# A change to a kernel

A Trainium2 kernel in raw Bass. Each change is traced through the code before it is run; then its result is given, and at the end why.

## The inputs

From the reference program:

~~~python
D_MODEL = 1024
BATCH = 1
SEQ = 256
DEPTH = 1
D_MIX = D_MODEL
D_CONV = D_MIX // 2
CONV_GROUPS = 8
D_GLA = D_MIX - D_CONV
GLA_HEADS = 4
HEAD_V = D_GLA // GLA_HEADS
HEAD_K = HEAD_V // 2
D_GLA_K = GLA_HEADS * HEAD_K
GATE_RANK = 16
GATE_NORMALIZER = 16.0
CHUNK = 64
D_FF = 2816
CONV_WIDTH = 3
EPS = 1e-6
SPLIT_SIZES = (D_CONV, D_CONV, D_CONV,
               D_GLA_K, D_GLA_K, D_GLA, D_GLA,
               GATE_RANK, GATE_RANK)
D_IN = sum(SPLIT_SIZES)
QBLK = 128
P_DIM = 256
MLA_HEADS = 8
Q_LORA = 256
KV_LORA = 128
NOPE_D = 64
ROPE_D = 32
V_D = 64
ROPE_THETA = 10000.0
ML_HEADS = 4
ML_HD = 128
ML_W = ML_HEADS * ML_HD
CONV_K = 4
MIX_W = MLA_HEADS * V_D + ML_W
IN_W = Q_LORA + KV_LORA + ROPE_D + ML_W + ML_W + ML_HEADS + ML_HEADS
N_GROUPS = 4
EXPERTS_PER_GROUP = 8
N_EXPERTS = N_GROUPS * EXPERTS_PER_GROUP
TOP_K = 2
D_EXPERT = 256
MOE_BLK = 128
_drawn_inputs = setup_inputs
def setup_inputs(seed=0):
    out = dict(first_inputs(seed))
    for name, value in second_inputs(seed + 1).items():
        if name != "x":
            out[name + "_2"] = value
    return out
def setup_inputs(seed=0):
    import zlib
    import numpy as np
    out = dict(_drawn_inputs(seed))
    spreads = {}
    factors = {'gate_bias_fwd': 2.871,
     'gate_bias_bwd': 2.804,
     'q_norm_g_2': 8.0,
     'kv_norm_g_2': 7.984,
     'conv_b_2': 3.882,
     'b_igate_2': 64.0,
     'mh_norm_g_2': 13.791,
     'ml_skip_2': 24.863,
     'b_router_group_2': 64.0,
     'b_router_expert_2': 42.057,
     'norm_ple_g_2': 64.0,
     'norm_ffn_g_2': 6.189}
    for name, (base, spread) in spreads.items():
        noise = np.random.default_rng([zlib.crc32(name.encode()), seed]).standard_normal(out[name].shape)
        drawn = base * np.exp(spread * noise) if base else spread * noise
        out[name] = jnp.asarray(drawn.astype(out[name].dtype))
    for name, factor in factors.items():
        out[name] = (out[name] * factor).astype(out[name].dtype)
    return out
~~~

## The kernel

This version passes the check below. Parts that the changes do not touch are left out, as marked.

~~~python
from contextlib import ExitStack
import numpy as np
import concourse.bass as bass
from concourse import mybir
F32 = mybir.dt.float32
F32R = mybir.dt.float32r
BF16 = mybir.dt.bfloat16
I32 = mybir.dt.int32
ALU = mybir.AluOpType
ACT = mybir.ActivationFunctionType
AX = mybir.AxisListType.X
P = 128
SEQ = 256
TB = SEQ // P
D = 1024
KD = D // P
# ... lines 17 to 19 left out
CH = 64
# ... lines 21 to 50 left out
def build(nc, a, out):
    with ExitStack() as ctx:
        sems = {}
        STEPS = {
# ... lines 55 to 61 stand in the diff
                         ("pw_done", 4), ("half_back", 1)),
            "act_mix1": (("lr_ready", 1), ("q_ready", 1), ("ln_ready", 1), ("k_ready", 1), ("v_ready", 2),
# ... lines 64 to 68 left out
                         ("floor_ready", 1), ("raw_ready", 3), ("wexp_ready", 1), ("raw_late", 3), ("wexp_late", 3),
                         ("mv_ready", 2), ("e_ready", 6), ("pT_ready", 1), ("ple_turned", 2)),
# ... lines 71 to 84 stand in the diff
                          ("pw_ready", 4)),
        }
        shared = {}
        for group, steps in STEPS.items():
            base = 0
            for step, count in steps:
                shared[step] = (group, base)
                base += count
        def at(name, n):
            return n + shared[name][1] if name in shared else n
        def sig(name):
            name = shared[name][0] if name in shared else name
            if name not in sems:
                sems[name] = ctx.enter_context(nc.semaphore(name))
            return sems[name]
        def sb(name, shape, dt=F32):
            return ctx.enter_context(nc.sbuf_tensor(name, shape, dt))
        ps = ctx.enter_context(nc.psum_tensor("ps", [P, 8, 512], F32))
        x_tok = sb("x_tok", [P, TB, D])
        hh_at = -(-nc.sbuf_base // 32) * 32
        hh = sb("hh", [P, 2 * TB * D])
        hn = hh[:, 0:TB * D].rearrange("p (b d) -> p b d", b=TB)
        hT = hh[:, TB * D:2 * TB * D].rearrange("p (k t) -> p k t", k=KD)
# ... lines 108 to 124 left out
        stat = sb("stat", [P, 64])
        small = sb("small", [P, 48])
        cw = sb("cw", [P, 132])[:]
        arena_at = -(-nc.sbuf_base // 32) * 32
        NAR = 19072 - (arena_at // 4 + 19072) % 8
        arena = sb("arena", [P, NAR])
# ... lines 131 to 133 left out
        def rounded(name, base, word, n):
            return nc.alloc_sbuf_tensor_at(name, [P, n], F32R, offset=base + 4 * word).ap()
# ... lines 136 to 140 left out
        off = [0]
        def take(n):
            o = off[0]
            off[0] += n
            assert off[0] <= NAR, off
            return arena[:, o:o + n]
        def v3(t, a_):
            return t.rearrange("p (a b) -> p a b", a=a_)
# ... lines 149 to 182 left out
        h1 = [v3(rounded("h1_high", junk_at, 0, 2 * D), KD), v3(rounded("h1_low", hh_at, 0, 2 * D), KD)]
        y1 = [v3(rounded("y1_high", arena_at, NAR - UNIT, 2 * D), KD), v3(rounded("y1_low", hh_at, 2 * D, 2 * D), KD)]
        off[0] = 0
        iot0 = take(SEQ + CAP + 1)
        iot = iot0[:, 1:]
        ustrict = take(P)
# ... lines 189 to 192 left out
        quarter = v3(take(32), 2)
        pos = take(2)
        off[0] += -off[0] % 8
# ... lines 196 to 204 stand in the diff
        PTOK = off[0] - 512
        frow3 = tmpP.rearrange("p a b c -> p (a b c)")[0:44, 0:3 * P].rearrange("r (t c) -> r t c", t=3)
        FRONT = NAR - 4 * UNIT
        assert off[0] <= FRONT
        off[0] = FRONT
# ... lines 210 to 213 left out
        KEEP = off[0]
        assert (arena_at // 4 + KEEP) % 8 == 0
        w_up_parts = rounded("w_up_parts", arena_at, KEEP, 8192).rearrange("p (c part k n) -> p c part k n", c=4, part=2, k=KD)
        w_up_hl = [w_up_parts[:, :, part] for part in range(2)]
        uact_hl = [v4(t, 2, 2) for t in split_pair("uact", arena_at, KEEP + 8192, 1024)]
        hT_hl = [v3(t, KD) for t in split_pair("hT", W_at, 0, 2048)]
# ... lines 220 to 222 left out
        off[0] = KEEP
        csq = take(256)
        nmax, rsum = (v3(take(16), TB) for _ in range(2))
        off[0] += 16
        off[0] += 208
# ... lines 228 to 237 left out
        kTa = v3(take(2048), A_HEADS)
        assert off[0] <= KEEP + UNIT
# ... lines 240 to 246 stand in the diff
        off[0] = KEEP + 2 * UNIT
        szT = v3(take(1024), 4)
# ... lines 249 to 251 left out
        assert off[0] <= NAR
        off[0] = FRONT
        qTa = v3(take(2048), A_HEADS)
        v2 = v4(take(TB * A_HEADS * (VD + 1)), TB, A_HEADS)
        gat = v3(take(3 * 256), 3)
        assert off[0] <= KEEP
# ... lines 258 to 262 left out
        SA = ((0, 0, 4, 4), (1, 0, 2, 6), (1, 2, 2, 7), (0, 4, 4, 5), (1, 4, 2, 0), (1, 6, 2, 1))
        ST = ((0, 0, 2), (0, 2, 2), (1, 0, 4), (0, 4, 2), (0, 6, 2), (1, 4, 4))
        ST_BANK = (3, 7, 0, 1, 3, 7)
        PV = ((0, 0, 4), (0, 1, 5), (1, 0, 6), (1, 1, 7))
# ... lines 267 to 285 left out
        off[0] = ROUTE
# ... lines 287 to 339 left out
        def par_c(name, i, n=1):
            c = col[name] + i
            return par[:, c:c + n]
# ... lines 343 to 384 left out
        OUT_PARTS = ((0, 0, 512, 5), (1, 0, 512, 7), (0, 512, 1024, 4), (1, 512, 768, 6), (1, 768, 1024, 0))
# ... lines 386 to 405 left out
        KV_AT = (((5, 0), (1, 0), (5, 256)), ((0, 0), (6, 0), (0, 256)))
# ... lines 407 to 410 left out
        def _(sp):
# ... lines 412 to 523 left out
            for b, half, name, count in ((0, 1, "out_half", 1), (0, 0, "out_half", 2), (1, 0, "out_ready", 1), (1, 1, "out_half", 3)):
                sp.wait_ge(sig(name), count)
                o = slice(512 * half, 512 * half + 512)
                sp.dma_start(out[0, b * P:(b + 1) * P, o], hn[:, b, o]).then_inc(sig("stored"), 16)
            sp.wait_ge(sig("stored"), 64)
        @block.gpsimd
        def _(pool):
# ... lines 531 to 542 left out
            pool.affine_select(out=mask2[:, 0, :], in_=mask2[:, 0, :], compare_op=ALU.is_ge, fill=0.0, base=0,
                               pattern=[[1, P]], channel_multiplier=-1).then_inc(sig("mask_cut"), 1)
            pool.affine_select(out=mask2[:, 1, :], in_=mask2[:, 1, :], compare_op=ALU.is_ge, fill=0.0, base=0,
                               pattern=[[-1, P]], channel_multiplier=1).then_inc(sig("mask_cut"), 1)
            pool.wait_ge(sig("mask_cut"), 2)
            pool.affine_select(out=mask2[:, :, 0:CH], in_=mask2[:, :, 0:CH], compare_op=ALU.is_ge, fill=0.0,
                               base=CH - 1, pattern=[[0, 2], [0, CH]], channel_multiplier=-1).then_inc(sig("mask_cut"), 1)
            pool.affine_select(out=mask2[:, :, CH:P], in_=mask2[:, :, CH:P], compare_op=ALU.is_ge, fill=0.0,
                               base=-CH, pattern=[[0, 2], [0, CH]], channel_multiplier=1).then_inc(sig("mask_cut"), 1)
            pool.wait_ge(sig("dense_high"), 1)
            pool.tensor_tensor(piece(panel_hl(0)[1], 0, 0), piece(panel(0), 0, 0),
                               piece(panel_hl(0)[0], 0, 0).bitcast(F32), ALU.subtract).then_inc(sig("q_low"), 1)
# ... lines 555 to 561 stand in the diff
            for i in range(ROPE // 2):
                inv = float(np.float32(1.0) / np.float32(np.float32(THETA) ** (np.float32(2 * i) / np.float32(ROPE))))
                pool.memset(invf[:, i:i + 1], inv).then_inc(sig("cleared2"), 1)
                n += 1
                pool.wait_ge(sig("cleared2"), n)
# ... lines 567 to 585 stand in the diff
            pool.memset(mrow[0:1, P:3 * P], NEG).then_inc(sig("mask_built"), 1)
            pool.wait_ge(sig("down_high"), 2 * (NPAIR - 1) + 1)
            pool.tensor_tensor(last_dn[1][0], DN[0][:, 0], last_dn[0][0].bitcast(F32), ALU.subtract).then_inc(sig("last_low"), 1)
            pool.wait_ge(sig("last_low"), at("last_low", 1))
            pool.wait_ge(sig("mlp_done"), 1)
            pool.memset(xmT[:, :, 0:3], 0.0).then_inc(sig("edges_ready"), 1)
# ... lines 592 to 598 stand in the diff
                o = (slice(None), slice(2 * q, 2 * q + 2))
                pool.wait_ge(sig("dense_high"), 32 + 8 + n + 1)
                pool.tensor_tensor(wo_low[h][o], PAN[4 + h][o], wo_part(h, q).bitcast(F32), ALU.subtract).then_inc(sig("dense_rest"), 1)
# ... lines 602 to 610 left out
            pool.tensor_tensor(xcT[:], xcT[:], par_c("ml_skip_2", 0, 4).unsqueeze(2).broadcast_to([P, 4, SEQ]), ALU.mult)                .then_inc(sig("gates_folded"), 1)
            pool.tensor_tensor(szT[:], szT[:], par_c("mh_norm_g_2", 0, 4).unsqueeze(2).broadcast_to([P, 4, SEQ]), ALU.mult)                .then_inc(sig("gates_folded"), 1)
# ... lines 613 to 622 left out
            for b in range(TB):
                pool.wait_ge(sig("std_ready"), 2 * 4 + b + 1)
                pool.tensor_scalar(stat[:, 16 + b:17 + b], stat[:, 16 + b:17 + b], EPS, None, ALU.add).then_inc(sig("step_clear"), 1)
                pool.wait_ge(sig("step_clear"), 4 + b)
                pool.tensor_tensor(stat[:, 18 + b:19 + b], stat[:, 16 + b:17 + b], minus_half, ALU.pow).then_inc(sig("rple_ready"), 1)
            for b in range(TB):
                pool.wait_ge(sig("sum_ready"), b + 1)
                pool.tensor_tensor(stat[:, 22 + b:23 + b], small[:, 38 + b:39 + b], minus_half, ALU.pow).then_inc(sig("ms_ready"), 1)
        @block.scalar
        def _(act):
# ... lines 633 to 650 left out
            def hand_over(r, b):
                n = 2 * r + b
                for h in range(2):
# ... lines 654 to 657 left out
                    act.activation(junk[:, 512 * h:512 * h + 512], ps[:, 4 + 2 * b + h, :], ACT.Square, scale=D ** -0.5,
                                   accum_out=stat[:, 60 + h:61 + h]).then_inc(sig("ysq_ready"), 1)
                if n == 3:
                    act.wait_ge(sig("am_done"), at("am_done", 1))
# ... lines 662 to 664 left out
                act.activation(stat[:, 42 + 4 * r + b:43 + 4 * r + b], stat[:, 40 + 4 * r + b:41 + 4 * r + b], ACT.Sqrt,
                               bias=stat[:, 61:62]).then_inc(sig("ystd_ready"), 1)
                c = 4 * (r + 1) + b
                for h in range(2):
                    act.wait_ge(sig("xh_ready"), 2 * n + h + 1)
                    act.activation(junk[:, 512 * h:512 * h + 512], x_tok[:, b, 512 * h:512 * h + 512], ACT.Square, scale=D ** -0.5,
                                   accum_out=stat[:, 62 + h:63 + h]).then_inc(sig("xhsq_ready"), 1)
                act.wait_ge(sig("xms_ready"), n + 1)
                act.wait_ge(sig("xhsq_ready"), 2 * n + 2)
                act.activation(stat[:, c + 2:c + 3], stat[:, c:c + 1], ACT.Sqrt, bias=stat[:, 63:64]).then_inc(sig("std_ready"), 1)
                act.wait_ge(sig("rstd_ready"), n + 1)
                act.mul(hn[:, b, 512:D], x_tok[:, b, 512:D], stat[:, c + 2:c + 3]).then_inc(sig("hn_half"), 1)
            def round_h(j):
                b, h = divmod(j, 2)
                act.wait_ge(sig("hT_ready"), 4 + j + 1)
                o = (slice(None), slice(4 * h, 4 * h + 4), slice(b * P, b * P + P))
                act.copy(hT_hl[0][o], hT[o]).then_inc(sig("hT_high"), 1)
# ... lines 682 to 911 left out
            def exp_scores(n):
                b, h, heads, bank = SA[n]
# ... lines 914 to 988 left out
            def last_weight():
                act.wait_ge(sig("moe_done"), 2)
                act.dma_start(gbc[:], a["final_norm_g_2"].rearrange("(a n) -> a n", a=1).broadcast_to([P, D])).then_inc(sig("gbc_landed"), 16)
# ... lines 992 to 999 left out
            def turned_ple(j):
                b, h = divmod(j, 2)
                act.wait_ge(sig("hT_done"), 4 * 4 + TURN_ORDER.index(j) + 1)
# ... lines 1003 to 1006 left out
            def round_hp(j):
                b, h = divmod(j, 2)
                o = (slice(None), slice(4 * h, 4 * h + 4), slice(b * P, b * P + P))
                if j % 2:
                    act.wait_ge(sig("hT_ready"), 4 * 4 - 1 + TURN_ORDER.index(j) + 1)
                else:
                    act.wait_ge(sig("ple_turned"), at("ple_turned", j // 2 + 1))
                act.copy(hpT[0][o], hT[o]).then_inc(sig("y1_high"), 1)
            def gated(n):
                b, lo, hi, bank = OUT_PARTS[n]
                act.wait_ge(sig("rple_ready"), b + 1)
                act.wait_ge(sig("pg_done"), n + 1)
                act.activation(sgate[:, b, lo:hi], ps[:, bank, 0:hi - lo], ACT.Sigmoid, scale=stat[:, 18 + b:19 + b]).then_inc(sig("sgate_ready"), 1)
# ... lines 1020 to 1025 left out
            def squares_ple(b):
# ... lines 1027 to 1029 left out
                act.activation((junk[:], hn[:, 0, :])[b], x_tok[:, b, :], ACT.Square, scale=D ** -0.5,
                               accum_out=stat[:, 16 + b:17 + b]).then_inc(sig("std_ready"), 1)
            def scaled(b, half):
# ... lines 1033 to 1035 left out
                act.activation(hn[o], hn[o], ACT.Copy, scale=stat[:, 22 + b:23 + b]).then_inc(sig("out_half"), 1)
# ... lines 1037 to 1039 left out
            act.copy(x_tok[:, 1, 0:512], ps[:, 6, :]).then_inc(sig("xs_ready"), 1)
# ... lines 1041 to 1068 left out
        def _(dve):
# ... lines 1070 to 1073 left out
            def normed(b):
                std = stat[:, 2 + b:3 + b]
                dve.wait_ge(sig("std_ready"), b + 1)
                link(dve.reciprocal(std, std))
                dve.tensor_scalar(hn[:, b, :], x_tok[:, b, :], std, None, ALU.mult).then_inc(sig("hn_ready"), 1)
# ... lines 1079 to 1082 left out
            for j in range(4):
                b, h = divmod(j, 2)
                dve.wait_ge(sig("hT_done"), j + 1)
                dve.tensor_tensor(hT[:, 4 * h:4 * h + 4, b * P:(b + 1) * P], ps[:, j, :].rearrange("p (k t) -> p k t", k=4),
                                  par_c("norm_mix_pre", 4 * h, 4).unsqueeze(2).broadcast_to([P, 4, P]),
                                  ALU.mult).then_inc(sig("hT_ready"), 1)
# ... lines 1089 to 1094 stand in the diff
            def hand_over(r, gain):
                dve.wait_ge(sig("gbc_landed"), 16 * (r + 1))
                for b in range(TB):
                    n = 2 * r + b
                    dve.wait_ge(sig("y_done"), n + 1)
                    for h in (1, 0):
                        if h == 0:
                            dve.wait_ge(sig("ysq_ready"), 2 * n + 1)
                            dve.tensor_scalar(stat[:, 40 + 4 * r + b:41 + 4 * r + b], stat[:, 60:61], EPS, None,
                                              ALU.add).then_inc(sig("yms_ready"), 1)
# ... lines 1105 to 1111 stand in the diff
                    link(dve.reciprocal(ry, ry))
                    dve.wait_ge(sig("yg_ready"), 2 * n + 2)
                    for h in range(2):
                        o = (slice(None), b, slice(512 * h, 512 * h + 512))
                        dve.scalar_tensor_tensor(x_tok[o], hn[o], ry, x_tok[o], ALU.mult, ALU.add).then_inc(sig("xh_ready"), 1)
# ... lines 1117 to 1119 left out
                    dve.wait_ge(sig("xhsq_ready"), 2 * n + 1)
                    dve.tensor_scalar(stat[:, c:c + 1], stat[:, 62:63], EPS, None, ALU.add).then_inc(sig("xms_ready"), 1)
# ... lines 1122 to 1129 stand in the diff
                        for j in (2 * b, 2 * b + 1):
                            lower_h(j)
                if r == 1:
                    turn_out(r + 1, gain, 2)
                    turn_out(r + 1, gain, 3)
            def lower_h(j):
# ... lines 1136 to 1138 left out
                dve.tensor_tensor(hT_hl[1][o], hT[o], hT_hl[0][o].bitcast(F32), ALU.subtract).then_inc(sig("hT_low"), 1)
            for j in range(4):
# ... lines 1141 to 1143 left out
                dve.tensor_tensor(h1[1][o], hT[o], h1[0][o].bitcast(F32), ALU.subtract).then_inc(sig("h1_low"), 1)
            def remainder(n, chunks=range(4)):
                for c in chunks:
                    dve.wait_ge(sig("dense_high"), 4 * n + c + 1)
                    dve.tensor_tensor(piece(panel_hl(n)[1], n, c), piece(panel(n), n, c),
                                      piece(panel_hl(n)[0], n, c).bitcast(F32), ALU.subtract).then_inc(sig("dense_low"), 1)
# ... lines 1150 to 1159 left out
            for d, name in enumerate(("gate_bias_fwd", "gate_bias_bwd")):
                dve.wait_ge(sig("pre_done"), at("pre_done", d + 1))
                dve.tensor_tensor(v3(zz[:, d, :], 2), v3(ps[:, 4 + d, :], 2),
                                  par_c(name, 0, 2).unsqueeze(2).broadcast_to([P, 2, SEQ]), ALU.add).then_inc(sig("z_ready"), 1)
# ... lines 1164 to 1173 left out
            dve.tensor_tensor(v3(tmp[:, 0, :], 8), totf[:, 0:8].unsqueeze(2).broadcast_to([P, 8, CH]),
                              v3(cum[:, 0, :], 8), ALU.subtract).then_inc(sig("rest_half"), 1)
            link(dve.tensor_tensor(tmp[:, 1, :], cum[:, 1, :], la[:, 1, :], ALU.subtract))
            dve.tensor_tensor(v3(cum[:, 1, :], 8), totf[:, 8:16].unsqueeze(2).broadcast_to([P, 8, CH]),
                              v3(tmp[:, 1, :], 8), ALU.subtract).then_inc(sig("cum_ready"), 1)
# ... lines 1179 to 1205 left out
            for k in range(3):
                dve.wait_ge(sig("kv_done"), at("kv_done", 3))
                for d in range(2):
                    bank, o = KV_AT[d][k]
# ... lines 1210 to 1253 left out
            for b in range(TB):
                o = (slice(None), slice(4, 8), slice(b * P, b * P + P))
                dve.wait_ge(sig("y1_high"), b + 2)
                dve.tensor_tensor(y1[1][o], yT[o], y1[0][o].bitcast(F32), ALU.subtract).then_inc(sig("y1_low"), 1)
            remainder(7, (2, 3))
            def split_up(p, q, chunks=range(4)):
                for c in chunks:
                    i, g = divmod(c, 2)
                    dve.wait_ge(sig("up_high"), p * 4 + c + 1)
                    dve.tensor_tensor(w_up_hl[1][:, c], U[q][:, :, g, i * P:(i + 1) * P],
                                      w_up_hl[0][:, c].bitcast(F32), ALU.subtract).then_inc(sig("up_low"), 1)
            split_up(0, 0)
            hand_over(0, "norm_ffn_pre")
            def conv_mlp(p, q, h, more=True):
# ... lines 1268 to 1285 left out
                def lower_down(i):
                    dve.wait_ge(sig("down_high"), p * 2 + i + 1)
                    dve.tensor_tensor(w_dn_hl[1][:, i], DN[q][:, i], w_dn_hl[0][:, i].bitcast(F32),
                                      ALU.subtract).then_inc(sig("down_low"), 1)
# ... lines 1290 to 1313 left out
            for i in range(2):
# ... lines 1315 to 1327 left out
                if i == 0:
                    dve.wait_ge(sig("down_high"), p * 2 + 2)
                    dve.tensor_tensor(last_dn[1][1], DN[0][:, 1], last_dn[0][1].bitcast(F32), ALU.subtract).then_inc(sig("down_low"), 1)
                dve.wait_ge(sig("uact_ready"), p + 2 + i)
                dve.wait_ge(sig("uact_high"), p + 1 + i)
                dve.tensor_tensor(uact_hl[1][:, 0, i], uact[0][:, i], uact_hl[0][:, 0, i].bitcast(F32), ALU.subtract)\
                   .then_inc(sig("uact_low"), 1)
            hand_over(1, "norm_mix_g_2")
            for j in range(4):
# ... lines 1337 to 1339 left out
                dve.tensor_tensor(h1[1][o], hT[o], h1[0][o].bitcast(F32), ALU.subtract).then_inc(sig("hT_low"), 1)
            def lower_xm(c):
                o = (slice(None), slice(None), slice(c * P, c * P + P))
                dve.wait_ge(sig("dense_high"), 32 + c + 1)
# ... lines 1344 to 1350 stand in the diff
            MAGIC = 12582912.0
            LIM = 3.1415925
            each = quarter.unsqueeze(1).broadcast_to([P, TB, 2, ROPE // 2])
            link(dve.tensor_copy(ptk, pos.bitcast(I32)))
            link(dve.tensor_tensor(ang, ptk.unsqueeze(2).unsqueeze(3).broadcast_to([P, TB, 2, ROPE // 2]),
                                   invf.unsqueeze(1).unsqueeze(1).broadcast_to([P, TB, 2, ROPE // 2]), ALU.mult))
            link(dve.scalar_tensor_tensor(turns, ang, float(1 / TWO_PI), each, ALU.mult, ALU.add))
            link(dve.tensor_scalar(turns, turns, MAGIC, MAGIC, ALU.add, ALU.subtract))
# ... lines 1359 to 1361 left out
            link(dve.tensor_scalar(arg, arg, LIM, -LIM, ALU.min, ALU.max))
            dve.sem_inc(sig("ang_ready"), 1)
            lower_xm(1)
            for b in range(TB):
                dve.wait_ge(sig("c_done"), at("c_done", b + 1))
                dve.tensor_tensor(ift[:, b, :], ps[:, 2 + b, QL + KVL + ROPE:QL + KVL + ROPE + 8], bif,
                                  ALU.add).then_inc(sig("gz_ready"), 1)
            lower_xm(2)
            lower_xm(3)
            dve.wait_ge(sig("cstd_ready"), at("cstd_ready", 1))
            link(dve.reciprocal(stat[:, 48:52], stat[:, 48:52]))
            for b in range(TB):
                for n, o in ((QL, 0), (KVL, QL)):
                    c = 48 + 2 * b + (o > 0)
                    dve.tensor_scalar(cn[:, b, o:o + n], ps[:, 2 + b, o:o + n], stat[:, c:c + 1], None,
                                      ALU.mult).then_inc(sig("cn_ready"), 1)
# ... lines 1378 to 1380 left out
            sin, cos = (sc[:, :, n:n + 1, :].broadcast_to([P] + half) for n in range(2))
# ... lines 1382 to 1384 left out
            for n, op in ((0, ALU.subtract), (1, ALU.add)):
                dve.tensor_tensor(krt.rearrange("p b (d n c) -> p b d n c", d=2, n=2)[:, :, :, n, :],
                                  kro[0][:, :, n:n + 1, :].broadcast_to([P] + half),
                                  kro[1][:, :, n:n + 1, :].broadcast_to([P] + half), op).then_inc(sig("gk_ready"), 1)
            tq = trig.rearrange("p b (d n c) -> p b d n c", d=2, n=2)
            dve.tensor_scalar(tq[:, :, 0], cos, A_SCALE, None, ALU.mult).then_inc(sig("gk_ready"), 1)
# ... lines 1391 to 1394 left out
            ins.then_inc(sig("gk_ready"), 1)
            dve.wait_ge(sig("gln_ready"), at("gln_ready", 1))
            dve.scalar_tensor_tensor(ift[:, :, 4:8], ift[:, :, 4:8], 0.0, flog, ALU.min, ALU.subtract).then_inc(sig("flog_ready"), 1)
            def lower_z(c):
                o = (slice(None), slice(None), slice(c * P, c * P + P))
                dve.wait_ge(sig("dense_high"), 32 + 4 + c + 1)
                dve.tensor_tensor(z_low[o], PAN[1][o], proj_high[:, c].bitcast(F32), ALU.subtract).then_inc(sig("dense_rest"), 1)
            lower_z(0)
            lower_z(1)
            gi, gz, gb = (gat[0:4, n, :] for n in range(3))
            for b in range(TB):
                dve.wait_ge(sig("cT_done"), at("cT_done", b + 1))
                dve.tensor_tensor(cT[:, :, b * P:(b + 1) * P], v3(ps[:, b, 0:384], 3),
                                  par_c("q_norm_g_2", 0, 3).unsqueeze(2).broadcast_to([P, 3, P]), ALU.mult)\
                   .then_inc(sig("cT_ready"), 1)
# ... lines 1410 to 1412 left out
            link(dve.tensor_tensor_scan(gb, onesr[0:4], gz, 0.0, ALU.mult, ALU.add))
# ... lines 1414 to 1419 stand in the diff
                raw, high, low = latent_piece(j)
                dve.wait_ge(sig("lat_high"), at("lat_high", j + 1))
                dve.tensor_tensor(low, raw, high.bitcast(F32), ALU.subtract).then_inc(sig("lat_low"), 1)
            def conv2(h, tap_done, done):
                dve.wait_ge(sig(tap_done), at(tap_done, h % 2 + 1))
                for tap in range(1, 4):
                    ins = dve.scalar_tensor_tensor(xcT[:, h, :], xmT[:, h, tap:tap + 256], par_c("conv_w_2", 4 * tap + h), xcT[:, h, :],
# ... lines 1427 to 1436 left out
            dve.wait_ge(sig("edges_ready"), 1)
# ... lines 1438 to 1441 left out
            dve.tensor_copy(ufl, ps[:, 6, 8:16]).then_inc(sig("ucol_ready"), 1)
# ... lines 1443 to 1477 left out
            def divide(h):
# ... lines 1479 to 1487 left out
                dve.tensor_tensor(hmt.rearrange("p b (h e) -> p b h e", h=4)[:, :, h, :], nd[:, :, 0:128],
                                  den.unsqueeze(2).broadcast_to([P, 2, P]), ALU.mult).then_inc(sig("hm_ready"), 1)
# ... lines 1490 to 1494 left out
            def attended(n):
                b, hq, bank = PV[n]
# ... lines 1497 to 1500 left out
                dve.tensor_tensor(v3(otok[:, b, 256 * hq:256 * hq + 256], 4), o[:, :, 0:VD],
                                  r.unsqueeze(2).broadcast_to([P, 4, VD]), ALU.mult).then_inc(sig("o_ready"), 1)
            def lower_out(n, k, b, src):
                o = (slice(None), slice(k, k + 4), slice(b * P, b * P + P))
                dve.wait_ge(sig("y1_high"), 3 + n + 1)
                dve.tensor_tensor(h1[1][o], src, h1[0][o].bitcast(F32), ALU.subtract).then_inc(sig("y1_low"), 1)
# ... lines 1507 to 1622 left out
            def lower_slots(half, n):
                bank, name = ((3, "ypa_ready"), (2, "ypb_ready"))[half]
# ... lines 1625 to 1686 left out
            def lower_hp(j):
# ... lines 1688 to 1690 left out
                dve.tensor_tensor(hpT[1][o], hT[o], hpT[0][o].bitcast(F32), ALU.subtract).then_inc(sig("y1_low"), 1)
            def lower_gate(n):
# ... lines 1693 to 1695 left out
                dve.tensor_tensor(wpg_low[h][o], wpg[h][o], wpg_high[h][o].bitcast(F32), ALU.subtract).then_inc(sig("dense_rest"), 1)
            def turned_ple(j):
                b, h = divmod(j, 2)
                dve.wait_ge(sig("hT_done"), 4 * 4 + TURN_ORDER.index(j) + 1)
                dve.tensor_tensor(hT[:, 4 * h:4 * h + 4, b * P:(b + 1) * P], v3(ps[:, TURN_BANK[j], :], 4),
                                  par_c("norm_ple_g_2", 4 * h, 4).unsqueeze(2).broadcast_to([P, 4, P]),
                                  ALU.mult).then_inc(sig("hT_ready"), 1)
            dve.wait_ge(sig("half_back"), at("half_back", rounds))
            for b in range(TB):
                dve.tensor_copy(x_tok[:, b, 512:D], ps[:, 5 + 2 * b, :]).then_inc(sig("x_ready"), 1)
# ... lines 1706 to 1709 left out
            dve.tensor_copy(x_tok[:, 0, 0:512], ps[:, 4, :]).then_inc(sig("x_ready"), 1)
# ... lines 1711 to 1724 left out
            def finished(n):
# ... lines 1726 to 1729 left out
                dve.tensor_tensor(x_tok[o], x_tok[o], sgate[o], ALU.add).then_inc(sig("xo_ready"), 1)
            def weighted(n):
# ... lines 1732 to 1734 left out
                dve.tensor_tensor(hn[o], x_tok[o], gbc[:, lo:hi], ALU.mult).then_inc(sig("weight_ready"), 1)
# ... lines 1736 to 1750 left out
            dve.tensor_scalar(hn[:, 1, 0:512], hn[:, 1, 0:512], stat[:, 23:24], None, ALU.mult).then_inc(sig("out_ready"), 1)
        @block.tensor
        def _(pe):
            def keep_busy(bank, n):
                for _ in range(n):
                    pe.matmul(ps[:, bank, :], zb[:, 0:P], zb[:], start=True, stop=True, skip_group_check=True)
            pe.wait_ge(sig("cleared"), 5)
            keep_busy(4, 6)
            pe.wait_ge(sig("ident_ready"), 1)
            pe.wait_ge(sig("rows_landed"), 16)
            pe.transpose(ps[:, 7, 0:NROW], prow[0:NROW, :], ident[0:NROW, 0:NROW]).then_inc(sig("par_done"), 1)
            keep_busy(4, 6)
            def turn_h(r, b, halves=range(2)):
# ... lines 1764 to 1774 stand in the diff
                pe.matmul(o, lhs[0], rhs[0], start=first, stop=False, skip_group_check=True)
                pe.matmul(o, lhs[0], rhs[1], start=False, stop=False, skip_group_check=True)
                return pe.matmul(o, lhs[1], rhs[0], start=False, stop=last_k, skip_group_check=True)
            def project_T(n, tile, bank, signal):
                for i in range(2):
                    pe.wait_ge(sig("dense_low"), 4 * n + tile + i + 1)
                    o = slice((tile + i) * P, (tile + i + 1) * P)
                    for k in range(KD):
                        w = [t[:, tile + i, k, :] if n == 0 else t[:, k, o] for t in panel_hl(n)]
                        last = product(ps[:, bank, 256 * i:256 * i + 256], w,
                                       [t[:, k, :] for t in h1], k == 0, k == KD - 1)
                last.then_inc(sig(signal), 1)
            for j in range(4):
                b, h = divmod(j, 2)
                pe.wait_ge(sig("hn_ready"), b + 1)
                for k in range(4):
                    last = pe.transpose(ps[:, j, k * P:(k + 1) * P], hn[:, b, (4 * h + k) * P:(4 * h + k + 1) * P], ident[:])
                last.then_inc(sig("hT_done"), 1)
# ... lines 1793 to 1798 left out
            for b in range(TB):
                for k in range(KD):
                    if k % 4 == 0:
                        pe.wait_ge(sig("hT_ready"), 2 * b + k // 4 + 1)
# ... lines 1803 to 1850 left out
            for k in range(3):
                for d in range(2):
                    c = (k, 3 - k)[d]
                    b, r = c // 2, 64 * (c % 2)
                    bank, o = KV_AT[d][k]
# ... lines 1856 to 1991 left out
            def down_last(b, i):
                pe.wait_ge(sig("uact_low"), NPAIR + i)
                if i == 0:
                    pe.wait_ge(sig("last_low"), at("last_low", 1))
# ... lines 1996 to 2013 left out
            last.then_inc(sig("am_done"), 1)
            pe.wait_ge(sig("y_done"), 4)
# ... lines 2016 to 2033 stand in the diff
            def tiles(low, banks, ready, base, signals, behind, between):
                for h in range(2):
                    for i in range(2):
                        c = 2 * h + i
                        pe.wait_ge(sig(ready), base + c + 1)
# ... lines 2039 to 2045 left out
            tiles(xm_low, (6, 7), "dense_low", 32, ("xm_done", "xm_done"), 0, compressed_done)
            pe.wait_ge(sig("cn_ready"), at("cn_ready", 4))
            for b in range(TB):
                for k in range(3):
                    last = pe.transpose(ps[:, b, k * P:(k + 1) * P], cn[:, b, k * P:(k + 1) * P], ident[:])
                last.then_inc(sig("cT_done"), 1)
            pe.wait_ge(sig("gk_ready"), at("gk_ready", 4))
# ... lines 2053 to 2058 left out
                    last = pe.transpose(ps[0:4, 5, 256 * n + b * P:256 * n + (b + 1) * P], ift[:, b, 4 * n:4 * n + 4], ident[:])
            last.then_inc(sig("turned_done"), 1)
# ... lines 2061 to 2068 stand in the diff
                pe.wait_ge(sig("gates_ready"), at("gates_ready", 1))
                pe.wait_ge(sig("xm_ready"), at("xm_ready", 2))
                for n, row in ((0, 0), (1, 2)):
                    for b in range(TB):
                        o = 8 * n + 4 * b
                        last = pe.transpose(ps[:, 6, o:o + 4], gat[0:4, row, b * P:(b + 1) * P], ident[0:4, 0:4])
                last.then_inc(sig("gT_done"), 1)
                spread_max(0)
            tiles(z_low, (2, 3), "dense_rest", 0, ("z2_done", "z2_late"), 2, turn_gates)
# ... lines 2078 to 2080 left out
            pe.wait_ge(sig("ct_low"), at("ct_low", 1))
            for hp in range(4):
                if hp % 2 == 0:
                    pe.wait_ge(sig("lat_low"), at("lat_low", hp // 2 + 1))
# ... lines 2085 to 2092 left out
            pe.wait_ge(sig("lat_low"), at("lat_low", 3))
            for i in range(2):
                pe.wait_ge(sig(("ucol_ready", "gi_ready")[i]), at(("ucol_ready", "gi_ready")[i], 1))
# ... lines 2096 to 2117 left out
            def scores(n):
                b, h, heads, bank = SA[n]
# ... lines 2120 to 2169 left out
            def attend(n):
                b, hq, bank = PV[n]
# ... lines 2172 to 2343 left out
            def down_half(n, g, j, fs=range(2)):
                half, bank = ((1, 2), (0, 3))[j]
# ... lines 2346 to 2489 left out
~~~

## The check

Each version is built for the chip and then run in the instruction-level simulator with its race detector on. The run must end, and the outputs must be finite and agree with the reference within bounds. A version can fail by a data race, a semaphore race, a deadlock, NaN or inf, wrong values, a read of memory that it has not written, or a refusal by the build. The simulator fills memory that was never written with NaN and refuses most reads of bytes that still belong to an earlier tile. The race detector takes semaphore waits and drains, with what follows from them, as order. Queue order serves between TensorE's matmuls and transposes, except in the row-tile case below; on another engine it does not order a compute instruction's write after an earlier compute instruction's read, whatever the distance. It also counts as data races, when nothing orders them, two engines on one PSUM bank and 32-partition quadrant, reads included; two matmuls from different row tiles of one tiling mode into one bank and quadrant; and two Pool instructions in which different Q7 cores both read or both write the same 16 partitions, the cores being counted from each operand's start partition. A wait on an engine's compute instruction covers its earlier compute instructions. Most reads of SBUF or PSUM bytes last written under another tensor's name are refused, padding included.

## Change 1, to the kernel above

~~~diff
--- before.py
+++ after.py
@@ -55,7 +55,7 @@
             "pe_mix1": (("par_done", 1), ("turned_par", 1), ("lr_done", 1), ("q_done", 1), ("pre_done", 2), ("k_done", 1), ("v_done", 2), ("gc_done", 2),
                         ("scores_done", 4), ("kot_done", 2), ("gv_done", 2), ("kv_done", 3), ("gb_done", 2),
                         ("o_done", 2), ("go_done", 2), ("onT_done", 2), ("u_done", 3), ("u_turned", 1)),
-            "pe_mix2": (("am_done", 1), ("c_done", 2), ("xm_done", 2), ("cT_done", 2), ("turned_done", 1), ("z2_done", 1),
+            "pe_mix2": (("am_done", 1), ("turn_first", 2), ("c_done", 2), ("xm_done", 2), ("cT_done", 2), ("turned_done", 1), ("z2_done", 1),
                         ("gT_done", 1), ("negM_done", 1), ("z2_late", 1), ("negM_late", 1), ("qa_done", 4), ("ka_done", 2), ("v2_done", 2),
                         ("mq_done", 2), ("sa_done", 3), ("sa_late", 3), ("mv_done", 2)),
             "pe_route": (("oT_done", 2), ("hmT_done", 2), ("pT_done", 1), ("y2_done", 1), ("y2_half", 1), ("y2_late", 1), ("logits_done", 2), ("rank_done", 1),
@@ -71,14 +71,14 @@
             "dve_mix1": (("params_out", 3), ("z_ready", 2), ("rest_half", 1), ("cum_ready", 1), ("qk_ready", 6), ("PT_ready", 4),
                          ("m_ready", 2), ("conv_a", 9), ("ya_ready", 1), ("oms_ready", 1), ("on_ready", 2),
                          ("yb_ready", 2)),
-            "dve_mix2": (("gz_ready", 2), ("cn_ready", 4), ("gk_ready", 4), ("cT_ready", 2),
-                         ("gates_ready", 1), ("ct_low", 1), ("lat_low", 3), ("conv2_done", 2), ("ucol_ready", 1),
+            "dve_mix2": (("hn_first", 1), ("hT_first", 2), ("gz_ready", 2), ("cn_ready", 4), ("gk_ready", 4), ("cT_ready", 2),
+                         ("gates_ready", 1), ("split_high", 1), ("split_low", 1), ("ct_low", 1), ("lat_low", 3), ("conv2_done", 2), ("ucol_ready", 1),
                          ("conv2_late", 2), ("qr_ready", 2), ("qr_late", 2),
                          ("max_ready", 6)),
             "landed_root": (("q0_landed", 16), ("uq_landed", 32)),
             "landed_root2": (("q1_landed", 16), ("wqk_landed", 16), ("wm_landed", 16)),
             "pool_root": (("q_low", 1),),
-            "pool_low": (("const2", 5), ("last_low", 1)),
+            "pool_low": (("const2", 9), ("last_low", 1)),
             "landed_late": (("xm_landed", 16), ("last_landed", 16)),
             "landed_later": (("zw_landed", 16), ("gate_landed", 16)),
             "dve_route": (("hmn_ready", 8), ("ym_ready", 2), ("sel_ready", 2), ("msub_ready", 1), ("first_count", 1), ("gsub_ready", 1),
@@ -196,9 +196,11 @@
         cwp = [take(12) for _ in range(2)]
         bns = v3(take(48), 8)
         ROUTE = off[0]
-        sel4 = v3(take(512), 4)
+        sel4 = v3(rounded("sel4", arena_at, off[0], 512), 4)
+        off[0] += 512
         cmask = take(256)
         onesr = take(256)
+        picked = v3(arena[:, ROUTE + 512:ROUTE + 1024], 4)
         off[0] += 144
         counts = take(P).bitcast(BF16)
         ptok = v3(take(512), 2)
@@ -240,7 +242,10 @@
         off[0] = KEEP + UNIT
         cT = v3(take(768), 3)
         xmT = v3(take(4 * 259), 4)
-        off[0] += 512
+        off[0] += 4
+        assert (arena_at // 4 + off[0]) % 8 == 0
+        maxima = rounded("maxima", arena_at, off[0], 256)
+        off[0] += 508
         am = v3(take(512), M_HEADS)
         vext = take(2 * 4 * 129).rearrange("p (b h e) -> p b h e", b=2, h=4)
         assert off[0] <= KEEP + 2 * UNIT
@@ -555,7 +560,7 @@
             pool.wait_ge(sig("q_low"), 1)
             pool.wait_ge(sig("x_ready"), 2)
             n = 0
-            for t, v in ((sel4, 0.0), (cmask, 0.0), (ustrict, 1.0), (onesr[0:4], 1.0), (quarter[:, 0, :], 0.0), (quarter[:, 1, :], 0.25)):
+            for t, v in ((sel4.bitcast(F32), 0.0), (picked, 0.0), (ustrict, 1.0), (quarter[:, 0, :], 0.0), (quarter[:, 1, :], 0.25)):
                 pool.memset(t, v).then_inc(sig("cleared2"), 1)
                 n += 1
                 pool.wait_ge(sig("cleared2"), n)
@@ -567,19 +572,26 @@
             pool.iota(iot0, pattern=[[1, SEQ + CAP + 1]], base=0, channel_multiplier=0,
                       allow_small_or_imprecise_dtypes=True).then_inc(sig("cleared2"), 1)
             pool.wait_ge(sig("cleared2"), n + 1)
-            pool.affine_select(out=sel4[0:4], in_=sel4[0:4], compare_op=ALU.not_equal, fill=-1.0, base=0,
+            pool.affine_select(out=picked[0:4], in_=picked[0:4], compare_op=ALU.not_equal, fill=-1.0, base=0,
                                pattern=[[-1, 4], [0, P]], channel_multiplier=1).then_inc(sig("const2"), 1)
             pool.wait_ge(sig("const2"), 1)
+            pool.tensor_copy(sel4[0:4], picked[0:4]).then_inc(sig("const2"), 1)
+            pool.tensor_copy(sel4[32:36], picked[0:4]).then_inc(sig("const2"), 1)
+            pool.wait_ge(sig("const2"), 3)
+            pool.memset(cmask, 0.0).then_inc(sig("const2"), 1)
+            pool.wait_ge(sig("const2"), 4)
+            pool.memset(onesr[0:4], 1.0).then_inc(sig("const2"), 1)
+            pool.wait_ge(sig("const2"), 5)
             pool.affine_select(out=cmask[:, 0:P], in_=cmask[:, 0:P], compare_op=ALU.is_ge, fill=NEG, base=0,
                                pattern=[[1, P]], channel_multiplier=-1).then_inc(sig("const2"), 1)
-            pool.wait_ge(sig("const2"), 2)
+            pool.wait_ge(sig("const2"), 6)
             pool.affine_select(out=ustrict, in_=ustrict, compare_op=ALU.is_gt, fill=0.0, base=0,
                                pattern=[[1, P]], channel_multiplier=-1).then_inc(sig("const2"), 1)
-            pool.wait_ge(sig("const2"), 3)
+            pool.wait_ge(sig("const2"), 7)
             pool.tensor_copy(counts[:, 0:P], ustrict).then_inc(sig("const2"), 1)
-            pool.wait_ge(sig("const2"), 4)
+            pool.wait_ge(sig("const2"), 8)
             pool.memset(counts[:, P:2 * P], 1.0).then_inc(sig("const2"), 1)
-            pool.wait_ge(sig("const2"), 5)
+            pool.wait_ge(sig("const2"), 9)
             pool.wait_ge(sig("up_low"), (NPAIR - 1) * 4)
             pool.memset(mrow[0:1, 0:CH], 1.0).then_inc(sig("mask_built"), 1)
             pool.memset(mrow[0:1, CH:P], 0.0).then_inc(sig("mask_built"), 1)
@@ -592,7 +604,8 @@
             pool.wait_ge(sig("edges_ready"), 1)
             pool.memset(vext[:, :, :, 128:129], 1.0).then_inc(sig("edges_ready"), 1)
             pool.memset(v2[:, :, :, VD:VD + 1], 1.0).then_inc(sig("edges_ready"), 1)
-            pool.wait_ge(sig("edges_ready"), 3)
+            pool.memset(maxima.bitcast(F32), 0.0).then_inc(sig("edges_ready"), 1)
+            pool.wait_ge(sig("edges_ready"), 4)
             pool.wait_ge(sig("conv2_late"), at("conv2_late", 2))
             def lower_wo(n):
                 h, q = WO_PARTS[n]
@@ -1089,6 +1102,14 @@
             def turn_out(r, gain, j):
                 b, h = divmod(j, 2)
                 bank = (j, j + 2 * b)[r == 2]
+                if r == 2 and h == 0:
+                    dve.wait_ge(sig("turn_first"), at("turn_first", b + 1))
+                    dve.tensor_tensor(hT[:, 0:2, b * P:(b + 1) * P], v3(ps[:, bank, 0:256], 2),
+                                      par_c(gain, 0, 2).unsqueeze(2).broadcast_to([P, 2, P]), ALU.mult).then_inc(sig("hT_first"), 1)
+                    dve.wait_ge(sig("hT_done"), 4 * r + j + 1)
+                    dve.tensor_tensor(hT[:, 2:4, b * P:(b + 1) * P], v3(ps[:, bank, 256:512], 2),
+                                      par_c(gain, 2, 2).unsqueeze(2).broadcast_to([P, 2, P]), ALU.mult).then_inc(sig("hT_ready"), 1)
+                    return
                 dve.wait_ge(sig("hT_done"), 4 * r + j + 1)
                 dve.tensor_tensor(hT[:, 4 * h:4 * h + 4, b * P:(b + 1) * P], v3(ps[:, bank, :], 4),
                                   par_c(gain, 4 * h, 4).unsqueeze(2).broadcast_to([P, 4, P]), ALU.mult).then_inc(sig("hT_ready"), 1)
@@ -1105,7 +1126,6 @@
                         dve.tensor_tensor(hn[:, b, 512 * h:512 * h + 512], ps[:, 4 + 2 * b + h, :], gbc[:, 512 * h:512 * h + 512],
                                           ALU.mult).then_inc(sig("yg_ready"), 1)
                         if h == 1 and b == 1 and r == 1:
-                            turn_out(r + 1, gain, 0)
                             turn_out(r + 1, gain, 1)
                     ry = stat[:, 42 + 4 * r + b:43 + 4 * r + b]
                     dve.wait_ge(sig("ystd_ready"), n + 1)
@@ -1122,8 +1142,15 @@
                     dve.wait_ge(sig("std_ready"), 2 * (r + 1) + b + 1)
                     dve.reciprocal(stat[:, c + 2:c + 3], stat[:, c + 2:c + 3]).then_inc(sig("rstd_ready"), 1)
                     dve.wait_ge(sig("rstd_ready"), n + 1)
-                    dve.tensor_scalar(hn[:, b, 0:512], x_tok[:, b, 0:512], stat[:, c + 2:c + 3], None,
-                                      ALU.mult).then_inc(sig("hn_ready"), 1)
+                    if n == 2:
+                        dve.tensor_scalar(hn[:, 0, 0:256], x_tok[:, 0, 0:256], stat[:, c + 2:c + 3], None,
+                                          ALU.mult).then_inc(sig("hn_first"), 1)
+                        dve.tensor_scalar(hn[:, 0, 256:512], x_tok[:, 0, 256:512], stat[:, c + 2:c + 3], None,
+                                          ALU.mult).then_inc(sig("hn_ready"), 1)
+                        turn_out(r + 1, gain, 0)
+                    else:
+                        dve.tensor_scalar(hn[:, b, 0:512], x_tok[:, b, 0:512], stat[:, c + 2:c + 3], None,
+                                          ALU.mult).then_inc(sig("hn_ready"), 1)
                     if r == 0:
                         for j in (2 * b, 2 * b + 1):
                             turn_out(r + 1, gain, j)
@@ -1344,7 +1371,7 @@
                 dve.tensor_tensor(xm_low[o], PAN[0][o], proj_high[:, c].bitcast(F32), ALU.subtract).then_inc(sig("dense_low"), 1)
             lower_xm(0)
             dve.wait_ge(sig("small_landed"), 16 * 8)
-            dve.wait_ge(sig("const2"), 3)
+            dve.wait_ge(sig("const2"), 7)
             TWO_PI = 2 * np.pi
             HI = 6.28125
             LO = float(TWO_PI - HI)
@@ -1414,6 +1441,10 @@
             link(dve.tensor_tensor(gi, gi, gb, ALU.subtract))
             link(dve.tensor_tensor_scan(gz, onesr[0:4], gi, 0.0, ALU.mult, ALU.max))
             dve.tensor_tensor(gb, gb, gz, ALU.add).then_inc(sig("gates_ready"), 1)
+            dve.wait_ge(sig("edges_ready"), 4)
+            dve.tensor_copy(maxima[0:4], gz).then_inc(sig("split_high"), 1)
+            dve.wait_ge(sig("split_high"), at("split_high", 1))
+            dve.tensor_tensor(maxima[32:36], gz, maxima[0:4].bitcast(F32), ALU.subtract).then_inc(sig("split_low"), 1)
             dve.wait_ge(sig("ct_high"), at("ct_high", 1))
             dve.tensor_tensor(cT_hl[1], cT, cT_hl[0].bitcast(F32), ALU.subtract).then_inc(sig("ct_low"), 1)
             for j in range(3):
@@ -1764,11 +1795,16 @@
                 for h in halves:
                     j = 2 * b + h
                     bank = (j, j + 2 * b)[r == 2]
-                    if h == 0:
+                    if h == 1:
+                        pe.wait_ge(sig("hn_half"), 2 * (r - 1) + b + 1)
+                    elif r == 2 and b == 0:
+                        pe.wait_ge(sig("hn_first"), at("hn_first", 1))
+                    else:
                         pe.wait_ge(sig("hn_ready"), 2 * r + b + 1)
-                    else:
-                        pe.wait_ge(sig("hn_half"), 2 * (r - 1) + b + 1)
                     for k in range(4):
+                        if r == 2 and h == 0 and k == 2:
+                            last.then_inc(sig("turn_first"), 1)
+                            pe.wait_ge(sig("hn_ready"), 2 * r + b + 1)
                         last = pe.transpose(ps[:, bank, k * P:(k + 1) * P], hn[:, b, (4 * h + k) * P:(4 * h + k + 1) * P], ident[:])
                     last.then_inc(sig("hT_done"), 1)
             def product(o, lhs, rhs, first, last_k):
@@ -2016,18 +2052,19 @@
             pe.sem_inc(sig("mlp_done"), 2)
             pe.wait_ge(sig("a2_landed"), 16)
             turn_h(2, 0)
-            keep_busy(2, 1)
             for b in range(TB):
                 for k in range(KD):
-                    if k % 4 == 0:
+                    if k == 0:
+                        pe.wait_ge(sig("hT_first"), at("hT_first", b + 1))
+                    elif k % 2 == 0 and k < 6:
                         pe.wait_ge(sig("hT_ready"), 4 * 2 + 2 * b + k // 4 + 1)
                     if b == 1 and k == 0:
                         pe.wait_ge(sig("am_ready"), at("am_ready", 1))
                     last = pe.matmul(ps[:, 2 + b, 0:424], hT[:, k, b * P:(b + 1) * P], wA[:, k, :],
                                      start=(k == 0), stop=(k == KD - 1))
-                    if b == 0 and k >= 6:
-                        turn_h(2, 1, (k - 6,))
                 last.then_inc(sig("c_done"), 1)
+                if b == 0:
+                    turn_h(2, 1)
             def compressed_done():
                 pe.wait_ge(sig("c_done"), at("c_done", 2))
                 pe.sem_inc(sig("a2_used"), 1)
@@ -2061,8 +2098,9 @@
             def spread_max(n):
                 if n == 1:
                     pe.wait_ge(sig("krope_spread"), at("krope_spread", 2))
+                pe.wait_ge(sig("split_low"), at("split_low", 1))
                 for i in range(2):
-                    last = pe.matmul(ps[:, (7, 4)[n], 256 * i:256 * i + 256], sel4[0:4, 2 * n + i, :], gat[0:4, 1, :],
+                    last = pe.matmul(ps[:, (7, 4)[n], 256 * i:256 * i + 256], sel4[0:36, 2 * n + i, :], maxima[0:36, :],
                                      start=True, stop=True)
                 last.then_inc(sig(("negM_done", "negM_late")[n]), 1)
             def turn_gates():
~~~

### Trace

1. The diff in order.
   - STEPS: `turn_first` (2) goes into `pe_mix2` between `am_done` and `c_done`. `hn_first`, `hT_first`, `split_high` and `split_low` go into `dve_mix2`. `const2` becomes 9.
   - Arena: `sel4` becomes a rounded tensor, `picked` is an alias over `cmask` and `onesr`, and `maxima` (256 words) is carved from the 512-word gap after `xmT`.
   - Pool: constants are rebuilt through `picked`, and a `maxima` memset is added under `edges_ready`.
   - DVE: `turn_out` splits for r=2, h=0. `turn_out(2, gain, 0)` moves after the row scaling of n=2, which is itself halved. A high/low split of `gz` goes into `maxima`.
   - PE: `turn_h` splits for r=2, h=0. The compress loop waits on `hT_first`, and `turn_h(2, 1)` moves after block 0's `c_done`. One `keep_busy` goes. `spread_max` contracts over 36 rows.

2. Arena placement. `sel4` keeps its 512 words, with `off[0] += 512` replacing the take. `picked` is `arena[:, ROUTE+512:ROUTE+1024]`, which is exactly `cmask` (256) and `onesr` (256). For `maxima`: 768 + 1036 + 4 = 1808, then 508 more makes 2316, equal to the former 768 + 1036 + 512. No space grows.

3. Pool constants. Does anything use `cmask` or `onesr` while `picked` is live? The `affine_select` on `picked` raises `const2` to 1, and the two copies into `sel4[0:4]` and `sel4[32:36]` raise it to 3. `pool.wait_ge(sig("const2"), 3)` precedes the memset of `cmask` (4), then `onesr` (5), the `cmask` cut (6), the `ustrict` cut (7), `counts` (8, 9). Each step waits for the last, so there is no Pool-to-Pool hazard. The copies at partitions 0 and 32 write different cores' partitions. DVE's wait moves from 3 to 7, covering `ustrict` and `onesr`. `last_low` gets base 9, incremented after the wait for 9. The counts close.

4. `maxima`. The memset is the fourth `edges_ready` increment after one plus two others. DVE waits for 4 before writing rows 0:4 and then 32:36. The subtraction reads `gz` and `maxima[0:4]`, both starting in quadrant 0, after `split_high`. Rows 4:32 are zero in both matmul operands and written under their own names. `sel4[0:36]` rows beyond the copies are zero as well, and rows 32:36 hold the same selector, so the product is selector times (high + low). The printed lines show no objection to a zero memset through `bitcast(F32)`.

5. `dve_mix2` order. The DVE program issues `hn_first` (1), `hT_first` for j=0 (2), `hT_first` for j=2 (3), then `gz_ready` from 4. The table gives bases 0, 1, 3. This agrees with program order. `split_high` and `split_low` follow `gates_ready` and precede `ct_low`, as in the table.

6. `pe_mix2` bases. `am_done` has base 0, `turn_first` base 1, `c_done` base 3. Thus `at("turn_first", 1)` = 2, `at("turn_first", 2)` = 3, `at("c_done", 1)` = 4, `at("c_done", 2)` = 5. Question: does PE issue these increments in that order?
   - `am_done` brings the value to 1.
   - `turn_h(2, 0)`, h=0: after k=0 and 1, `last.then_inc(sig("turn_first"), 1)` brings it to 2. DVE's wait for 2 in `turn_out(2, gain, 0)` is met by the right instruction.
   - Loop b=0 runs k=0..7, then `last.then_inc(sig("c_done"), 1)`, and the value is 3.
   - Only then `if b == 0: turn_h(2, 1)`, whose k=2 point raises `turn_first` to 4.
   - b=1 raises `c_done` to 5.
   The second and third increments of the table are swapped in the program.

7. What the swap reaches. DVE at n=3, after `hn_ready` reaches 6, calls `turn_out(2, gain, 2)`: b=1, h=0, bank = 2 + 2 = 4. It runs `dve.wait_ge(sig("turn_first"), at("turn_first", b + 1))`, that is `pe_mix2` >= 3, then reads `ps[:, 4, 0:256]`. The value 3 comes from the last compress matmul of block 0, which writes bank 2. The transposes into bank 4 come after it on PE, at `turn_h(2, 1)`, behind `hn_ready` >= 6.

8. Does another wait on DVE cover those transposes? The `hT_done` wait for 11 stands after the first `tensor_tensor`, so it protects only columns 256:512. `hn_ready` = 6 is DVE's own increment and releases PE; it holds nothing back on DVE. Is block 0's `c_done` perhaps late enough to help? It orders DVE only after the bank 2 matmuls. Even then PE's two transposes into bank 4 may start at the same moment as DVE's read, or after it. Nothing orders write before read, nor read before write. The Trainium skill (PSUM) says that a TensorE write and a VectorE read on the same bank and quadrant at once collide, so even disjoint columns would matter; here the columns are the same.

9. Does the program reach this place, or hang first? `turn_h(2, 0)` waits for `hn_first`, then `hn_ready` 5 (2 + 2 + 1), then `hn_half` 3, all supplied in n=2 before DVE needs anything from block 1. Block 0's compress waits for `hT_first` 2, `hT_ready` 9 (j=0) and 10 (j=1). The j=1 turn runs at b=1, h=1, and needs only `hT_done` 10. So `c_done` arrives with no dependence on n=3's later work, and DVE's wait for 3 is met. No cycle appears.

10. Other waits on `pe_mix2`. `c_done` 1 means value 4, now met by the second `turn_first`, which follows block 0's matmuls on the queue, so that is late rather than early. From 5 onward the totals agree again. All increments come from PE in issue order, so the skewed wait is a fixed misassignment, not several engines competing to meet it.

11. The removed `keep_busy(2, 1)` wrote bank 2 scratch that a `start=True` matmul overwrites; nothing printed reads it.

12. Forecast. One fault ranks first: `turn_out(2, gain, 2)` is released by block 0's `c_done` and reads bank 4 with nothing ordering it against the transposes that fill it. It holds on every schedule, because the increment order on PE is fixed. Stale or wrong values in `hT` would follow, but the detector should report the unordered PSUM accesses first. The constants and the `maxima` split look sound.

Verdict before the run: it fails with a data race (chance of passing: 4 in 100).

### Result

The version failed with a data race.

~~~text
PsumBankConflict: PSUM bank conflict (core 0): DVE READ(ps) and the earlier PE WRITE(ps) both use PSUM bank 0, partitions 0-31, and nothing orders them: the earlier instruction is PE instruction #2096 and engine DVE is only synchronized with PE instructions through #2094.
Prior Instruction I-5228 :  PE Matmult out=[dt.float32@ps_set+384:[[4096, 128], [1, 128]]] in=[dt.float32@ident_set:[[128, 128], [1, 128]], dt.float32@hh_set+384:[[4096, 128], [1, 128]]] start_tensor_calc=True stop_tensor_calc=True is_transpose=True tile_size=(128, 128) tile_position=(0, 0)  update:S[hT_done]++1
Current Instruction I-2237 : DVE TensorTensor wait:S[pe_mix2]>=2 out=[dt.float32@hh_set+2048:[[4096, 128], [256, 2], [1, 128]]] in=[dt.float32@ps_set:[[4096, 128], [1, 256]], dt.float32@par_set+33:[[128, 128], [1, 2], [0, 128]]] op=AluOpType.mult  update:S[dve_mix2]++1
~~~

## Why change 1 failed

Another version passed the same check. Against the failing version (the hunks that bear on the fault; one other is left out):

~~~diff
--- before.py
+++ after.py
@@ -55,7 +55,7 @@
             "pe_mix1": (("par_done", 1), ("turned_par", 1), ("lr_done", 1), ("q_done", 1), ("pre_done", 2), ("k_done", 1), ("v_done", 2), ("gc_done", 2),
                         ("scores_done", 4), ("kot_done", 2), ("gv_done", 2), ("kv_done", 3), ("gb_done", 2),
                         ("o_done", 2), ("go_done", 2), ("onT_done", 2), ("u_done", 3), ("u_turned", 1)),
-            "pe_mix2": (("am_done", 1), ("turn_first", 2), ("c_done", 2), ("xm_done", 2), ("cT_done", 2), ("turned_done", 1), ("z2_done", 1),
+            "pe_mix2": (("am_done", 1), ("turn_first", 1), ("c_first", 1), ("turn_next", 1), ("c_done", 1), ("xm_done", 2), ("cT_done", 2), ("turned_done", 1), ("z2_done", 1),
                         ("gT_done", 1), ("negM_done", 1), ("z2_late", 1), ("negM_late", 1), ("qa_done", 4), ("ka_done", 2), ("v2_done", 2),
                         ("mq_done", 2), ("sa_done", 3), ("sa_late", 3), ("mv_done", 2)),
             "pe_route": (("oT_done", 2), ("hmT_done", 2), ("pT_done", 1), ("y2_done", 1), ("y2_half", 1), ("y2_late", 1), ("logits_done", 2), ("rank_done", 1),
@@ -1101,13 +1101,13 @@
                                   ALU.mult).then_inc(sig("hT_ready"), 1)
             def turn_out(r, gain, j):
                 b, h = divmod(j, 2)
-                bank = (j, j + 2 * b)[r == 2]
+                bank = (j, (0, 1 + 4 * b)[h])[r == 2]
                 if r == 2 and h == 0:
-                    dve.wait_ge(sig("turn_first"), at("turn_first", b + 1))
+                    dve.wait_ge(sig(("turn_first", "turn_next")[b]), at(("turn_first", "turn_next")[b], 1))
                     dve.tensor_tensor(hT[:, 0:2, b * P:(b + 1) * P], v3(ps[:, bank, 0:256], 2),
                                       par_c(gain, 0, 2).unsqueeze(2).broadcast_to([P, 2, P]), ALU.mult).then_inc(sig("hT_first"), 1)
                     dve.wait_ge(sig("hT_done"), 4 * r + j + 1)
-                    dve.tensor_tensor(hT[:, 2:4, b * P:(b + 1) * P], v3(ps[:, bank, 256:512], 2),
+                    dve.tensor_tensor(hT[:, 2:4, b * P:(b + 1) * P], v3(ps[:, 4, 256:512], 2),
                                       par_c(gain, 2, 2).unsqueeze(2).broadcast_to([P, 2, P]), ALU.mult).then_inc(sig("hT_ready"), 1)
                     return
                 dve.wait_ge(sig("hT_done"), 4 * r + j + 1)
@@ -1794,7 +1794,7 @@
             def turn_h(r, b, halves=range(2)):
                 for h in halves:
                     j = 2 * b + h
-                    bank = (j, j + 2 * b)[r == 2]
+                    bank = (j, (0, 1 + 4 * b)[h])[r == 2]
                     if h == 1:
                         pe.wait_ge(sig("hn_half"), 2 * (r - 1) + b + 1)
                     elif r == 2 and b == 0:
@@ -1803,8 +1803,9 @@
                         pe.wait_ge(sig("hn_ready"), 2 * r + b + 1)
                     for k in range(4):
                         if r == 2 and h == 0 and k == 2:
-                            last.then_inc(sig("turn_first"), 1)
+                            last.then_inc(sig(("turn_first", "turn_next")[b]), 1)
                             pe.wait_ge(sig("hn_ready"), 2 * r + b + 1)
+                            bank = 4
                         last = pe.transpose(ps[:, bank, k * P:(k + 1) * P], hn[:, b, (4 * h + k) * P:(4 * h + k + 1) * P], ident[:])
                     last.then_inc(sig("hT_done"), 1)
             def product(o, lhs, rhs, first, last_k):
@@ -2062,11 +2063,11 @@
                         pe.wait_ge(sig("am_ready"), at("am_ready", 1))
                     last = pe.matmul(ps[:, 2 + b, 0:424], hT[:, k, b * P:(b + 1) * P], wA[:, k, :],
                                      start=(k == 0), stop=(k == KD - 1))
-                last.then_inc(sig("c_done"), 1)
+                last.then_inc(sig(("c_first", "c_done")[b]), 1)
                 if b == 0:
                     turn_h(2, 1)
             def compressed_done():
-                pe.wait_ge(sig("c_done"), at("c_done", 2))
+                pe.wait_ge(sig("c_done"), at("c_done", 1))
                 pe.sem_inc(sig("a2_used"), 1)
             def tiles(low, banks, ready, base, signals, behind, between):
                 for h in range(2):
~~~

`turn_h(2, 0)` sends all four h=0 transposes to bank 0, since `bank = (j, j + 2 * b)[r == 2]` gives 0 for j=0. The new `last.then_inc(sig("turn_first"), 1)` fires after k=1. DVE's wait, `pe_mix2` >= 2, is then met, and it reads `ps[:, bank, 0:256]` while PE still writes k=2 and k=3 into columns 256:512 of that bank. The message shows this pair: the DVE read waiting for `pe_mix2`>=2, synchronized only through PE #2094, and PE #2096 writing `ps_set+384` (k=3, with `hT_done`). PE's wait for `hn_ready` 5 holds nothing back, because DVE issues that increment before the read. The deciding rule, in the check and the Trainium skill (PSUM), goes by bank and quadrant, so disjoint columns do not help.

Earlier, DVE's only wait here was on `hT_done`, after the fourth transpose. The repair sets `bank = 4` from k=2 in `turn_h` and reads `ps[:, 4, 256:512]`, so the first half sits alone in bank 0. That cures it. On a chip the skill page predicts a `PSUM_COLLISION` with mostly wrong reads if the accesses overlap: harm, not run.

The trace in hindsight. The predicted kind was right, but by a wrong cause first: the message names bank 0 in `turn_out(2, gain, 0)`, not bank 4.
Step 6 passed that pair on the semaphore value alone. It also miscounts the swap: with `am_done` as the first, it is the third and fourth increments of the table that change places. Step 8 stated the same-bank rule but applied it only to bank 4.
Step 12 is false: "One fault ranks first: `turn_out(2, gain, 2)`"; the j=0 read comes earlier and fails first.
Step 3 is false in "write different cores' partitions": both copies span four partitions, so core 0 serves both; its conclusion stands.
The swap in step 6 is a real second fault by the code, though no run reports it. The passing version lacks it: `turn_first`, `c_first`, `turn_next`, `c_done` follow PE's order.

To carry over. When a completion signal is moved into the middle of a group of TensorE writes so that another engine may start early, check whether the remaining writes go to the same PSUM bank and quadrant, not only whether the columns differ.
